# A change to a kernel

A Trainium2 kernel in Tile. Each change is traced through the code before it is run; then its result is given, and at the end why.

## The inputs

From the reference program:

~~~python
D_MODEL = 1024
BATCH = 1
SEQ = 1024
DEPTH = 2
CONV_WIDTH_MIX = D_MODEL // 2
CONV_GROUPS = 8
CONV_K = 3
DIFF_HEADS = 4
DIFF_HEAD_DIM = 64
DIFF_WIDTH = DIFF_HEADS * 2 * DIFF_HEAD_DIM
IN_WIDTH = 3 * CONV_WIDTH_MIX + 3 * DIFF_WIDTH
SPLITS = [CONV_WIDTH_MIX, 2 * CONV_WIDTH_MIX, 3 * CONV_WIDTH_MIX,
          3 * CONV_WIDTH_MIX + DIFF_WIDTH, 3 * CONV_WIDTH_MIX + 2 * DIFF_WIDTH]
Q_BLOCK = 128
ROPE_THETA = 10000.0
SUBLN_EPS = 1e-5
RWKV_HEAD = 64
RWKV_HEADS = D_MODEL // RWKV_HEAD
LORA_DECAY = 64
LORA_AAA = 64
LORA_MV = 32
LORA_GATE = 160
GN_EPS = 64e-5
D_FF = 2816
FFN_CONV_K = 3
DN_ALPHA = (2 * DEPTH) ** 0.25
DN_BETA = (8 * DEPTH) ** -0.25
LN_EPS = 1e-5
N_EVEN = (DEPTH + 1) // 2
N_ODD = DEPTH // 2
kernel_name = 'hybrid_shortconv_diffattn_rwkv7_deepnorm'
~~~

The reference program's inputs, by name, type and shape:

~~~text
x: float32 [1, 1024, 1024]
ev_w_in: float32 [1, 1024, 3072]
ev_conv_w: float32 [1, 3, 512]
ev_lam_q1: float32 [1, 64]
ev_lam_k1: float32 [1, 64]
ev_lam_q2: float32 [1, 64]
ev_lam_k2: float32 [1, 64]
ev_subln_g: float32 [1, 128]
ev_w_out: float32 [1, 1024, 1024]
rw_mix: float32 [1, 6, 1024]
rw_w_r: float32 [1, 1024, 1024]
rw_w_k: float32 [1, 1024, 1024]
rw_w_v: float32 [1, 1024, 1024]
rw_w_o: float32 [1, 1024, 1024]
rw_w0: float32 [1, 1024]
rw_w1: float32 [1, 1024, 64]
rw_w2: float32 [1, 64, 1024]
rw_a0: float32 [1, 1024]
rw_a1: float32 [1, 1024, 64]
rw_a2: float32 [1, 64, 1024]
rw_g1: float32 [1, 1024, 160]
rw_g2: float32 [1, 160, 1024]
rw_k_k: float32 [1, 1024]
rw_k_a: float32 [1, 1024]
rw_r_k: float32 [1, 16, 64]
rw_gn_g: float32 [1, 1024]
rw_gn_b: float32 [1, 1024]
rw_v0: float32 [0, 1024]
rw_v1: float32 [0, 1024, 32]
rw_v2: float32 [0, 32, 1024]
ffn_w_up: float32 [2, 1024, 5632]
ffn_conv_w: float32 [2, 3, 5632]
ffn_conv_b: float32 [2, 5632]
ffn_w_down: float32 [2, 2816, 1024]
ln1_g: float32 [2, 1024]
ln1_b: float32 [2, 1024]
ln2_g: float32 [2, 1024]
ln2_b: float32 [2, 1024]
~~~

## The kernel

This version passes the check below. Parts that the changes do not touch are left out, as marked.

~~~python
import itertools
import math
from contextlib import ExitStack
import numpy as np
import concourse.bass as bass
import concourse.tile as tile
from concourse import mybir
from concourse._compat import with_exitstack
F32 = mybir.dt.float32
F32R = mybir.dt.float32r
AF = mybir.ActivationFunctionType
ALU = mybir.AluOpType
AX = mybir.AxisListType
P = 128
T = 1024
D = 1024
KT = D // P
FF = 2816
NC = FF // P
ALPHA = 4.0 ** 0.25
LN_EPS = 1e-5
GN_EPS = 64e-5
SUB_EPS = 1e-5
LAM_INIT = 0.8 - 0.6 * math.exp(-0.0)
DECAY_C = math.exp(-0.5)
NEG = -1.0e30
AHEAD = 1500
_cols = {}
_n = 0
for _name, _w in (
    ("conv", 12), ("subg", 1),
    ("f0w", 132), ("f0b", 44), ("f1w", 132), ("f1b", 44),
    ("mix", 48), ("w0", 8), ("a0", 8), ("kk", 8), ("ka", 8), ("rk", 8), ("gng", 8), ("gnb", 8),
    ("l0g", 8), ("l0b", 8), ("l1g", 8), ("l1b", 8), ("l2g", 8), ("l2b", 8),
):
    _cols[_name] = (_n, _w)
    _n += _w
NPAR = _n
class Kern:
    def __init__(self, ctx, tc, ins, out):
        self.ctx, self.tc, self.nc = ctx, tc, tc.nc
        self.ins, self.out = ins, out
        nc = self.nc
        self.uid = 0
        self.pu = ctx.enter_context(tc.tile_pool(name="pu", bufs=40))
        self.pw = ctx.enter_context(tc.tile_pool(name="pw", bufs=6))
        self.pr = ctx.enter_context(tc.tile_pool(name="pr", bufs=2))
        self.ph = ctx.enter_context(tc.tile_pool(name="ph", bufs=2))
        self.ps = ctx.enter_context(tc.tile_pool(name="ps", bufs=4))
        self.pc = ctx.enter_context(tc.tile_pool(name="pc", bufs=1))
        self.pA = ctx.enter_context(tc.tile_pool(name="pA", bufs=2, space=bass.MemoryType.PSUM))
        self.pB = ctx.enter_context(tc.tile_pool(name="pB", bufs=4, space=bass.MemoryType.PSUM))
        self.pd = ctx.enter_context(tc.tile_pool(name="pd", bufs=1, space=bass.MemoryType.DRAM))
        self.par = self.pc.tile([P, NPAR], F32, name="par")
        nc.sync.dma_start(self.par, ins["par"])
        self.ident = self.pc.tile([P, P], F32, name="ident")
        nc.sync.dma_start(self.ident, ins["ident"])
        self.mhalf = self.pc.tile([P, 16], F32, name="mhalf")
        nc.vector.memset(self.mhalf, -0.5)
    def nm(self, s):
        self.uid += 1
        return f"{s}_{self.uid}"
    def U(self, s="u", dt=F32, shape=(P, 1024)):
        return self.pu.tile(list(shape), dt, tag="u", name=self.nm(s))
    def W(self, s="w", dt=F32R):
        return self.pw.tile([P, 1024], dt, tag="w", name=self.nm(s))
    def RAW(self, s="raw"):
        return self.pr.tile([P, 1024], F32, tag="raw", name=self.nm(s))
    def H(self, s="h"):
        return self.ph.tile([P, 512], F32, tag="h", name=self.nm(s))
    def S(self, w, s="s", tag=None, bufs=None):
        kw = {"bufs": bufs} if bufs else {}
        return self.ps.tile([P, w], F32, tag=tag or f"s{w}", name=self.nm(s), **kw)
    def A(self, s="psA"):
        return self.pA.tile([P, 1024], F32, tag="A", name=self.nm(s))
    def B(self, s="psB"):
        return self.pB.tile([P, 512], F32, tag="B", name=self.nm(s))
    def pc_(self, name, i=0):
        o, w = _cols[name]
        return self.par[:, o + i:o + i + 1]
    def split(self, raw, hi, lo):
        self.nc.scalar.copy(hi, raw)
        self.nc.vector.tensor_sub(lo, raw, hi.bitcast(F32))
    def load_split(self, src, alloc, s="w"):
        raw = self.RAW()
        self.nc.sync.dma_start(raw, src)
        hi, lo = alloc(s + "h", F32R), alloc(s + "l", F32R)
        self.split(raw, hi, lo)
        return hi, lo
    def mm3(self, ps, ah, al, bh, bl, first, last):
        nc = self.nc
        nc.tensor.matmul(ps, ah, bh, start=first, stop=False)
        nc.tensor.matmul(ps, ah, bl, start=False, stop=False)
        nc.tensor.matmul(ps, al, bh, start=False, stop=last)
    def split_half(self, src, s="x"):
        t = self.U(s, F32R)
        self.nc.scalar.copy(t[:, :512], src)
        self.nc.vector.tensor_sub(t[:, 512:], src, t[:, :512].bitcast(F32))
        return t
    def col_tile(self, ps, wh, wl, xs, h):
        for kt in range(KT):
            ks = slice(kt * P, kt * P + P)
            x = xs[h][kt]
            self.mm3(ps, wh[:, ks], wl[:, ks], x[:, :512], x[:, 512:], kt == 0, kt == KT - 1)
    def ln_stats(self, r):
        nc = self.nc
        st = self.S(12, "bst")
        for j in range(2):
            nc.vector.bn_stats(st[:, j * 6:j * 6 + 6], r[:, j * 512:j * 512 + 512])
        mv = self.S(2, "mv")
        nc.vector.bn_aggr(mv, st)
        rs = self.S(1, "rstd")
        nc.gpsimd.tensor_scalar(rs, mv[:, 1:2], 1.0, LN_EPS, ALU.mult, ALU.add)
        nc.gpsimd.tensor_tensor(rs, rs, self.mhalf[:, 0:1], op=ALU.pow)
        return mv, rs
    def ln_norm(self, r):
        mv, rs = self.ln_stats(r)
        self.nc.vector.tensor_scalar(r, r, mv[:, 0:1], rs, ALU.subtract, ALU.mult)
        return r
    def bc_row(self, src_row, scale=None):
        t = self.U("bc")
        self.nc.sync.dma_start(t, src_row.broadcast_to([P, D]))
        if scale is not None:
            self.nc.gpsimd.tensor_scalar(t, t, scale, 0.0, ALU.mult, ALU.add)
        return t
    def ln_affine(self, dst, z, gbc, bbc, eng):
        eng.tensor_tensor(dst, z, gbc, op=ALU.mult)
        eng.tensor_tensor(dst, dst, bbc, op=ALU.add)
    def to_channels(self, zs, half, gname, bname, xs=None, xf=None):
        nc = self.nc
        hs = slice(half * 512, half * 512 + 512)
        for kt in range(KT):
            ps = self.B("tp")
            for j in range(4):
                nc.tensor.transpose(ps[:, j * P:j * P + P], zs[j][:, kt * P:kt * P + P], self.ident)
            dst = xf[kt][:, hs] if xf is not None else self.H("xfull")
            nc.scalar.activation(dst, ps, AF.Identity, bias=self.pc_(bname, kt), scale=self.pc_(gname, kt))
            if xs is not None:
                x = self.U("x", F32R)
                nc.vector.tensor_copy(x[:, :512], dst)
                nc.vector.tensor_sub(x[:, 512:], dst, x[:, :512].bitcast(F32))
                xs[half].append(x)
    def ffn(self, l, xs, acc, tail):
        nc = self.nc
        wup, wdn = self.ins["wup"], self.ins["wdn"]
        groups = [list(range(2 * i, 2 * i + 2)) for i in range(9)] + [[18, 19, 20, 21]]
        bname, wname = f"f{l}b", f"f{l}w"
        for gi, grp in enumerate(groups):
            gt, wd = [], []
            for c in grp:
                wd.append(self.load_split(wdn[l, c], self.U, "wd"))
                cv = []
                for part in range(2):
                    ct = part * NC + c
                    wh, wl = self.load_split(wup[l, ct], self.W, "wu")
                    ps = self.A("up")
                    for h in range(2):
                        self.col_tile(ps[:, h * 512:h * 512 + 512], wh, wl, xs, h)
                    cc = self.U("cv")
                    nc.scalar.activation(cc, ps, AF.Identity, bias=self.pc_(bname, ct), scale=self.pc_(wname, 88 + ct))
                    nc.vector.scalar_tensor_tensor(cc[:, 1:], ps[:, :T - 1], self.pc_(wname, 44 + ct), cc[:, 1:], ALU.mult, ALU.add)
                    nc.vector.scalar_tensor_tensor(cc[:, 2:], ps[:, :T - 2], self.pc_(wname, ct), cc[:, 2:], ALU.mult, ALU.add)
                    if part == 0:
                        nc.scalar.activation(cc, cc, AF.Silu)
                    cv.append(cc)
                nc.vector.tensor_mul(cv[1], cv[0], cv[1])
                gh, gl = self.U("gh", F32R), self.U("gl", F32R)
                self.split(cv[1], gh, gl)
                gt.append((gh, gl))
            last = gi == len(groups) - 1
            n = len(grp)
            for t in range(8):
                tsl = slice(t * P, t * P + P)
                for dh in range(2):
                    ds_ = slice(dh * 512, dh * 512 + 512)
                    ps = self.B("dn")
                    for i in range(n):
                        self.mm3(ps, gt[i][0][:, tsl], gt[i][1][:, tsl], wd[i][0][:, ds_], wd[i][1][:, ds_], i == 0, i == n - 1)
                    nc.vector.tensor_add(acc[t][:, ds_], acc[t][:, ds_], ps)
                if last:
                    tail(t, acc[t])
    def make_tail(self, gi, bi, row, mode):
        nc = self.nc
        res = {"acc": [], "z": []}
        if mode == "out":
            res["g"], res["b"] = self.bc_row(row[0]), self.bc_row(row[1])
        else:
            res["g"], res["b"] = self.bc_row(row[0], ALPHA), self.bc_row(row[1], ALPHA)
        def tail(t, r):
            z = self.ln_norm(r)
            if mode == "out":
                o = self.U("o")
                self.ln_affine(o, z, res["g"], res["b"], nc.vector if t >= 5 else nc.gpsimd)
                nc.sync.dma_start(self.out[t * P:t * P + P, :], o)
                return
            if t == 0:
                if mode == "hl":
                    res["xs"] = [[], []]
                else:
                    res["xf"] = [self.U("xf") for _ in range(KT)]
            res["z"].append(z)
            an = self.U("acc")
            self.ln_affine(an, z, res["g"], res["b"], nc.gpsimd)
            if mode == "f32":
                nc.sync.dma_start(res["spill"][t], an)
            else:
                res["acc"].append(an)
            if t % 4 == 3:
                zs = res["z"][t - 3:t + 1]
                self.to_channels(zs, t // 4, gi, bi, res.get("xs"), res.get("xf"))
        return tail, res
    def out_proj(self, w, yhl, resid, tail):
        nc = self.nc
        ws = [self.load_split(w[kt], self.W if kt < 3 else self.U, "wo") for kt in range(KT)]
        for t in range(8):
            r = self.U("res")
            nc.sync.dma_start(r, resid[t])
            for dh in range(2):
                ds_ = slice(dh * 512, dh * 512 + 512)
                ps = self.B("op")
                for kt in range(KT):
                    yh, yl = yhl(kt, t)
                    self.mm3(ps, yh, yl, ws[kt][0][:, ds_], ws[kt][1][:, ds_], kt == 0, kt == KT - 1)
                tail(t, r, dh, ps)
    def mixer0(self):
        nc, ins = self.nc, self.ins
        xs = [[], []]
        for kt in range(KT):
            raw = self.RAW()
            nc.sync.dma_start(raw, ins["xT"][kt])
            for h in range(2):
                xs[h].append(self.split_half(raw[:, h * 512:h * 512 + 512]))
        cosT = self.U("cos")
        sinT = self.U("sin")
        mneg = self.pc.tile([P, P], F32, tag="sq", name="mneg")
        ones = self.pc.tile([P, 1], F32, name="ones")
        nc.sync.dma_start(cosT, ins["cosT"])
        nc.sync.dma_start(sinT, ins["sinT"])
        nc.sync.dma_start(mneg, ins["mneg"])
        nc.vector.memset(ones, 1.0)
        subg = self.pc.tile([P, 1], F32, name="subg")
        nc.gpsimd.tensor_scalar(subg, self.pc_("subg"), 1.0 - LAM_INIT, 0.0, ALU.mult, ALU.add)
        lamt = self.H("lam")
        lamv = lamt[:, 0:256].rearrange("p (a b) -> p a b", b=64)
        nc.sync.dma_start(lamv, ins["lam"].broadcast_to([P, 4, 64]))
        lam = self.pc.tile([P, 4], F32, name="lam")
        lp = lamt[:, 256:384].rearrange("p (a b) -> p a b", b=64)
        nc.vector.tensor_mul(lp[:, 0, :], lamv[:, 0, :], lamv[:, 1, :])
        nc.vector.tensor_mul(lp[:, 1, :], lamv[:, 2, :], lamv[:, 3, :])
        nc.vector.tensor_reduce(lam[:, 0:2], lp, axis=AX.X, op=ALU.add)
        nc.scalar.activation(lam[:, 0:2], lam[:, 0:2], AF.Exp)
        nc.vector.tensor_sub(lam[:, 2:3], lam[:, 0:1], lam[:, 1:2])
        nc.vector.tensor_scalar(lam[:, 3:4], lam[:, 2:3], 1.0, LAM_INIT, ALU.mult, ALU.add)
        win = ins["win"]
        qk = {}
        vt = {}
        ya, yb = [None] * 4, [None] * 4
        def proj_half(w, h):
            ps = self.B("pj")
            self.col_tile(ps, w[0], w[1], xs, h)
            return ps
        def qk_unit(hd, which):
            w = self.load_split(win[12 + which * 4 + hd], self.W, "wq")
            f, rot = self.U("qf"), self.U("qr")
            for h in range(2):
                ps = proj_half(w, h)
                nc.scalar.activation(f[:, h * 512:h * 512 + 512], ps, AF.Copy, scale=0.125 if which == 0 else 1.0)
                yield
            for b in range(2):
                nc.sync.dma_start(rot[b * 64:b * 64 + 32, :], f[b * 64 + 32:b * 64 + 64, :])
                nc.sync.dma_start(rot[b * 64 + 32:b * 64 + 64, :], f[b * 64:b * 64 + 32, :])
            nc.vector.tensor_mul(f, f, cosT)
            nc.vector.tensor_mul(rot, rot, sinT)
            nc.vector.tensor_add(f, f, rot)
            hi, lo = self.U("qh", F32R), self.U("ql", F32R)
            self.split(f, hi, lo)
            qk[hd, which] = (hi, lo)
            yield
        def v_unit(hd):
            w = self.load_split(win[20 + hd], self.W, "wv")
            f = self.U("vf")
            for h in range(2):
                ps = proj_half(w, h)
                nc.scalar.copy(f[:, h * 512:h * 512 + 512], ps)
                yield
            hi, lo = self.U("vh", F32R), self.U("vl", F32R)
            for h in range(2):
                ps = self.B("vt")
                for j in range(4):
                    t = h * 4 + j
                    nc.tensor.transpose(ps[:, j * P:j * P + P], f[:, t * P:t * P + P], self.ident)
                hs = slice(h * 512, h * 512 + 512)
                nc.scalar.copy(hi[:, hs], ps)
                nc.vector.tensor_sub(lo[:, hs], ps, hi[:, hs].bitcast(F32))
            vt[hd] = (hi, lo)
            yield
        def conv_unit(ct):
            w = self.load_split(win[4 + ct], self.W, "wc")
            c = self.U("cc")
            for h in range(2):
                ps = proj_half(w, h)
                nc.scalar.copy(c[:, h * 512:h * 512 + 512], ps)
                yield
            w = self.load_split(win[8 + ct], self.W, "wc")
            u = self.U("cu")
            for h in range(2):
# ... lines 307 to 312 left out
            nc.vector.scalar_tensor_tensor(c[:, 2:], u[:, :T - 2], self.pc_("conv", ct), c[:, 2:], ALU.mult, ALU.add)
            w = self.load_split(win[ct], self.W, "wc")
            for h in range(2):
                ps = proj_half(w, h)
# ... lines 317 to 320 left out
        def softmax_tile(hd, i, ats, sub):
            L = (i + 1) * P
# ... lines 323 to 341 left out
            nc.vector.tensor_mul(rz[:, 1:2], rz[:, 1:2], lam[:, 3:4])
            nc.vector.tensor_scalar(pm[1][:, :L], pm[1][:, :L], rz[:, 1:2], None, ALU.mult)
            nc.vector.scalar_tensor_tensor(pm[0][:, :L], pm[0][:, :L], rz[:, 0:1], pm[1][:, :L], ALU.mult, ALU.subtract)
            for g in range((i + 4) // 4):
                n = min(4, i + 1 - g * 4)
                ps = self.B("at")
                for j in range(n):
                    nc.tensor.transpose(ps[:, j * P:j * P + P], pm[0][:, (g * 4 + j) * P:(g * 4 + j + 1) * P], self.ident)
                psv = ps.rearrange("p (j q) -> p j q", q=P)[:, :n, :]
                hv = ats[0][g].rearrange("p (j q) -> p j q", q=256)[:, :n, sub * P:sub * P + P]
                lv = ats[1][g].rearrange("p (j q) -> p j q", q=256)[:, :n, sub * P:sub * P + P]
                nc.scalar.copy(hv, psv)
                nc.vector.tensor_sub(lv, psv, hv.bitcast(F32))
        def attention(hd, pump):
            ot = self.U("ot")
            yb[hd] = ot
            for qp in range(4):
                ng = (2 * qp + 1) // 4 + 1
                ats = ([self.U("ath", F32R) for _ in range(ng)], [self.U("atl", F32R) for _ in range(ng)])
                for sub in range(2):
                    softmax_tile(hd, 2 * qp + sub, ats, sub)
                    pump()
                vh, vl = vt[hd]
                ps = self.B("oT")
                nj = 2 * qp + 2
                for j in range(nj):
                    o = 0 if j < nj - 1 else P
                    js = slice(j * P, j * P + P)
                    g, b = j // 4, (j % 4) * 256
                    self.mm3(ps[:, o:256], vh[:, js], vl[:, js], ats[0][g][:, b + o:b + 256], ats[1][g][:, b + o:b + 256], j == 0, j == nj - 1)
                nc.scalar.copy(ot[:, qp * 256:qp * 256 + 256], ps[:, :256])
            sq = self.U("sq")
            nc.scalar.activation(sq, ot, AF.Square)
            ps = self.B("ss")
            for t in range(8):
                nc.tensor.matmul(ps[:, t:t + 1], sq[:, t * P:t * P + P], ones, start=True, stop=True)
            rs = self.S(8, "rs")
            nc.vector.tensor_scalar(rs, ps[:, :8], 1.0 / P, SUB_EPS, ALU.mult, ALU.add)
            nc.gpsimd.tensor_tensor(rs, rs, self.mhalf[:, :8], op=ALU.pow)
            for h in range(2):
                ps = self.B("rb")
                for j in range(4):
                    t = h * 4 + j
                    nc.tensor.transpose(ps[:, j * P:j * P + P], rs[:, t:t + 1].broadcast_to([P, P]), self.ident)
                hs = slice(h * 512, h * 512 + 512)
                nc.vector.scalar_tensor_tensor(ot[:, hs], ot[:, hs], subg, ps, ALU.mult, ALU.mult)
        def seq(*gens):
            for g in gens:
                yield from g
        def run_all(g):
            for _ in g:
                pass
        run_all(seq(qk_unit(0, 0), qk_unit(0, 1), v_unit(0)))
        for hd in range(4):
            if hd < 3:
                fill = seq(qk_unit(hd + 1, 0), qk_unit(hd + 1, 1), v_unit(hd + 1), conv_unit(hd))
            else:
                fill = seq(conv_unit(3))
            attention(hd, lambda: (next(fill, None), next(fill, None)))
            run_all(fill)
        return self.token_operand(ya + yb)
    def token_operand(self, fs):
        ys = [[self.split_half(f[:, h * 512:h * 512 + 512], "y") for f in fs] for h in range(2)]
        def get(kt, t):
            y, o = ys[t // 4][kt], (t % 4) * P
            return y[:, o:o + P], y[:, 512 + o:512 + o + P]
        return get
    def rwkv(self, xf):
        nc, ins = self.nc, self.ins
        pc, pd = self.pc, self.pd
        par = self.par
        mixo = _cols["mix"][0]
        der = pc.tile([P, 80], F32, name="der")
        nc.vector.tensor_scalar(der[:, 0:48], par[:, mixo:mixo + 48], -1.0, 1.0, ALU.mult, ALU.add)
        for i, n in enumerate(("w0", "a0", "ka")):
            o = _cols[n][0]
            nc.vector.tensor_scalar(der[:, 48 + 8 * i:56 + 8 * i], par[:, o:o + 8], 0.5, 0.0, ALU.mult, ALU.add)
        nc.vector.tensor_scalar(der[:, 72:80], der[:, 64:72], -1.0, 1.0, ALU.mult, ALU.add)
        onem = lambda i: der[:, i:i + 1]
        hw0, ha0, hka, omk = (lambda c: der[:, 48 + c:49 + c]), (lambda c: der[:, 56 + c:57 + c]), (lambda c: der[:, 64 + c:65 + c]), (lambda c: der[:, 72 + c:73 + c])
        ind = pc.tile([P, 2], F32, name="ind")
        nc.sync.dma_start(ind, ins["ind"])
        blk = pc.tile([P, P], F32, tag="sq", name="blk")
        nc.sync.dma_start(blk, ins["blk"])
        msk = pc.tile([P, P], F32, name="msk")
        nc.sync.dma_start(msk, ins["msk"])
        gc = pc.tile([P, 2, 2, 2, 16], F32, name="gc")
        gateS = [pd.tile([4, P, T], F32, name=f"gateS{i}") for i in range(2)]
        rTS = [pd.tile([P, T], F32, name=f"rTS{i}") for i in range(8)]
        boS = [pd.tile([P, T], F32, name=f"boS{i}") for i in range(8)]
        xfS = [pd.tile([P, T], F32, name=f"xfS{i}") for i in range(8)]
        for kt in range(KT):
            nc.sync.dma_start(xfS[kt], xf[kt])
        bvS = [pd.tile([4, P, T], F32, name=f"bvS{i}") for i in range(2)]
        vS = [pd.tile([8, P, 512], F32, name=f"vS{i}") for i in range(2)]
        kS = [[pd.tile([4, P, 2, 512], F32, name=f"kS{q}_{i}") for i in range(2)] for q in range(4)]
        def variant(i, kt, x=None, h=None, eng=None):
            xm = self.U("xm")
            x = xf[kt] if x is None else x
            o, n = (0, T) if h is None else (h * 512, 512)
            nc.scalar.activation(xm[:, :n], x[:, o:o + n], AF.Identity, scale=onem(i * 8 + kt))
            f = 0 if o else 1
            (eng or nc.vector).scalar_tensor_tensor(xm[:, f:n], x[:, o + f - 1:o + n - 1], self.pc_("mix", i * 8 + kt), xm[:, f:n], ALU.mult, ALU.add)
            return xm
        def ahead(items, make, n=2):
            made = []
            for j in range(len(items) + n):
                if j < len(items):
                    made.append(make(items[j]))
                if j >= n:
                    yield items[j - n], made[j - n]
        def split2(src):
            t = self.U("xv", F32R)
            nc.vector.tensor_copy(t[:, :512], src)
            nc.vector.tensor_sub(t[:, 512:], src, t[:, :512].bitcast(F32))
            return t
        def spread(i, src=None):
            xs = [[], []]
            def make(kt):
                x = None
                if src is not None:
                    x = self.U("xf")
                    nc.sync.dma_start(x, src[kt])
                return variant(i, kt, x)
            for kt, xm in ahead(range(KT), make):
                for h in range(2):
                    xs[h].append(split2(xm[:, h * 512:h * 512 + 512]))
                yield
            return xs
        def lora1(steps):
            lws, pss = {}, {}
            for i, js in steps:
                for j in js:
                    lws[j] = self.W("lw", F32)
                    nc.sync.dma_start(lws[j], ins["lo1"][j])
                    pss[j] = [self.B("lo") for _ in range(2)]
            yield
            for kt, xms in ahead(range(KT), lambda kt: [variant(i, kt) for i, _ in steps]):
                for (i, js), xm in zip(steps, xms):
                    for j in js:
                        for h in range(2):
                            nc.tensor.matmul(pss[j][h], lws[j][:, kt * P:kt * P + P], xm[:, h * 512:h * 512 + 512], start=kt == 0, stop=kt == KT - 1)
                yield
            return pss
# ... lines 486 to 488 left out
        def loras():
            pss = yield from lora1([(5, (2, 3))])
            gf, gf2, tmp = self.U("gf"), self.U("gf2"), self.U("gtmp", F32R)
            for j, g in ((2, gf), (3, gf2)):
                for h in range(2):
                    nc.scalar.activation(g[:, h * 512:h * 512 + 512], pss[j][h], AF.Tanh, scale=0.5)
                nc.vector.tensor_scalar(g, g, 0.5, 0.5, ALU.mult, ALU.add)
            self.split(gf, gah, gal)
            nc.vector.tensor_copy(tmp, gf2)
            nc.vector.tensor_copy(gst, gf2)
            nc.vector.tensor_sub(gst[32:64, :], gf2[32:64, :], tmp[32:64, :].bitcast(F32))
            yield
            pss = yield from lora1([(1, (0,)), (4, (1,))])
            th = self.U("th")
            for h in range(2):
# ... lines 504 to 509 left out
        def project(xs, w, evac):
            for ct in range(8):
                wh, wl = self.load_split(w[ct], self.W, "wp")
                ps = self.A("pr")
                for h in range(2):
                    self.col_tile(ps[:, h * 512:h * 512 + 512], wh, wl, xs, h)
                    if h == 0:
                        yield
                evac(ct, ps)
                yield
        def drain(gen, n=1000):
            for _ in range(n):
                try:
                    next(gen)
                except StopIteration as e:
                    return e.value
        def r_evac(ct, ps):
            f = self.U("rT")
            nc.scalar.copy(f, ps)
            nc.sync.dma_start(rTS[ct], f)
        xs = [[], []]
        for h in range(2):
            for kt, xm in ahead(range(KT), lambda kt: variant(0, kt, h=h)):
                xs[h].append(split2(xm[:, :512]))
        lo = loras()
        for _ in project(xs, ins["wr"], r_evac):
            drain(lo, 1)
            drain(lo, 1)
        drain(lo)
        xs = drain(spread(2))
        w2a = self.load_split(ins["lo2"][2], self.W, "g2")
        raw = self.RAW()
        nc.sync.dma_start(raw, ins["lo2"][3])
        w2b, tmp = self.W("g2b"), self.W("g2t")
        nc.scalar.copy(tmp, raw)
        nc.scalar.copy(w2b[0:64, :], raw[0:64, :])
        nc.vector.tensor_sub(w2b[64:96, :], raw[64:96, :], tmp[64:96, :].bitcast(F32))
        for ct in range(8):
            cs = slice(ct * P, ct * P + P)
# ... lines 549 to 558 left out
        def lora2_w(j, lo_first):
            raw = self.RAW()
            nc.sync.dma_start(raw, ins["lo2"][j])
            st, tmp = self.U("l2s", F32R), self.U("l2t", F32R)
            hi, lo = (slice(64, 128), slice(0, 64)) if lo_first else (slice(0, 64), slice(64, 128))
            nc.scalar.copy(tmp, raw)
            nc.scalar.copy(st[hi, :], raw[hi, :])
            nc.vector.tensor_sub(st[lo, :], raw[lo, :], tmp[lo, :].bitcast(F32))
            return st
        w2s = lora2_w(0, False)
# ... lines 569 to 575 left out
        half = lambda h: slice(h * 64, h * 64 + 64)
        def lora2(st, rows, hi, cs):
            pss = []
            for h in range(2):
                hs = slice(h * 512, h * 512 + 512)
                ps = self.B("l2")
                nc.tensor.matmul(ps, st[:, cs], hi[:, hs], start=True, stop=False)
                nc.tensor.matmul(ps, st[rows, cs], hid[rows, hs], start=False, stop=True)
                pss.append(ps)
            return pss
# ... lines 586 to 650 left out
        def k_step(ct, psk):
            if ct == 7:
                xv.append(drain(spread(3, xfS)))
            if parts:
                drain(parts[-1])
            parts.append(k_evac(ct, psk))
            drain(parts[-1], 1)
        for j, _ in enumerate(project(xs, ins["wk"], k_step)):
            if j % 2 == 0 and parts:
                drain(parts[-1], 1)
        drain(parts[-1])
        def v_evac(ct, ps):
            f = self.U("vT")
# ... lines 664 to 680 left out
        ST = pc.tile([P, 2, 256], F32, name="ST")
        nc.gpsimd.memset(ST, 0.0)
        YS = [[pd.tile([P, 1024], F32, name=f"YS{q}_{i}") for i in range(2)] for q in range(4)]
        mbc = [msk[:, j * 64:j * 64 + 64].rearrange("p (o b t) -> p o b t", o=1, b=1).broadcast_to([P, 2, 2, 64]) for j in range(2)]
        Z = [self.W("z", F32) for _ in range(2)]
        for z in Z:
            nc.gpsimd.memset(z, 0.0)
        def prepare1(q, g, u):
            XS, AR, BKT = [], [], []
            tD = pd.tile([2, 32, 32, 32], F32, name=self.nm("tD"))
# ... lines 691 to 724 left out
            G = self.U("G")
# ... lines 726 to 729 left out
            R = self.W("R", F32)
# ... lines 731 to 745 left out
            tT = pd.tile([2, 32, 16, 2, 32], F32, name=self.nm("tT"))
            tU = pd.tile([32, 32, 32], F32, name=self.nm("tU"))
# ... lines 748 to 752 left out
        def prepare2(q, g, u):
            XS, tT, tU = u["XS"], u["tT"], u["tU"]
            TT = self.U("TT")
# ... lines 756 to 766 left out
            pm = self.H("pm")
            lo = [slice(64 * s, 64 * s + 32) for s in range(2)]
            hi = [slice(64 * s + 32, 64 * s + 64) for s in range(2)]
            for h in range(16):
                for s in range(2):
                    a = XS[s][:, h * 64:h * 64 + 64]
                    nc.tensor.matmul(pt[hi[s], h * 32:h * 32 + 32], a[lo[s], 32:64], a[lo[s], 0:32], start=True, stop=True)
            for s in range(2):
                nc.vector.tensor_copy(pm[hi[s], :].rearrange("p (h j a) -> p h j a", a=2, j=16), pt[hi[s], :512].rearrange("p (h a j) -> p h j a", a=2, j=16))
            yield
            pt = self.B("mg")
            for h in range(16):
                for s in range(2):
                    nc.tensor.matmul(pt[lo[s], h * 32:h * 32 + 32], pm[hi[s], h * 32:h * 32 + 32], TT[hi[s], h * 64 + 32:h * 64 + 64], start=True, stop=True)
            for s in range(2):
                nc.scalar.copy(tv[lo[s], :, 32:64], pt[lo[s], :].rearrange("p (h t) -> p h t", t=32))
            yield
            XV = []
            RB = self.U("rb")
# ... lines 786 to 797 left out
        def chunks(work, pump):
            ps_ = self.A("sq")
            po_ = self.B("po")
            at = []
            for w, (i, c) in enumerate(work):
                (q, g), u = units[i], U_[i]
                if c == 0:
                    u["O"] = self.U("O")
                    for s in range(2):
                        nc.scalar.copy(u["XV"][s][half(s), 0:256], ST[half(s), g, :])
                at.append((q, g, u, c, ps_[:, w * 512:w * 512 + 512], po_[:, w * 256:w * 256 + 256]))
            xss = []
            with hot():
                for q, g, u, c, ps, po in at:
                    for n, s, F, o, _ in heads:
                        nc.tensor.matmul(ps[F, n * 64:n * 64 + 64], u["XS"][s][:, o + c * 64:o + c * 64 + 64], u["XV"][s][:, c * 256 + n * 64:c * 256 + n * 64 + 64], start=True, stop=True)
                    xs = self.S(256, "xs")
                    nc.scalar.copy(xs, ps[:, 0:256])
                    xss.append(xs)
            for w, (q, g, u, c, ps, po) in enumerate(at):
                for n, s, F, _, _ in heads:
                    nc.tensor.matmul(po[F, n * 64:n * 64 + 64], u["RB"][F, n * 256 + c * 64:n * 256 + c * 64 + 64], u["XV"][s][F, c * 256 + n * 64:c * 256 + n * 64 + 64], start=w == 0 and n == 0, stop=False)
            pump()
            with hot():
                for (q, g, u, c, ps, po), xs in zip(at, xss):
                    for n, s, F, o, _ in heads:
                        nc.tensor.matmul(ps[F, 256 + n * 64:320 + n * 64], u["TT"][F, o + c * 64:o + c * 64 + 64], xs[F, n * 64:n * 64 + 64], start=True, stop=True)
                    for s in range(2):
                        nc.scalar.copy(u["XV"][s][half(s), c * 256:c * 256 + 256], ps[half(s), 256:512])
            pump()
            with hot():
                for q, g, u, c, ps, po in at:
                    if q == 3 and c == 3:
                        continue
                    for n, s, F, _, o in heads:
                        nc.tensor.matmul(ps[F, n * 64:n * 64 + 64], u["BKT"][s][:, o + c * P:o + c * P + 64], u["XV"][s][:, c * 256 + n * 64:c * 256 + n * 64 + 64], start=True, stop=True)
                    sm = self.S(256, "sm")
                    nc.vector.tensor_add(sm, ps[:, 0:256], ST[:, g, :])
                    gv = lambda F: gc[F, g, :, :, 4 * q + c:4 * q + c + 1].rearrange("p a h o -> p (a h) o").broadcast_to([F.stop - F.start, 4, 64])
                    v4 = lambda ap: ap.rearrange("p (n v) -> p n v", v=64)
                    if c < 3:
                        for s in range(2):
                            F = half(s)
                            nc.vector.tensor_tensor(v4(u["XV"][s][F, c * 256 + 256:c * 256 + 512]), v4(sm[F, :]), gv(F), op=ALU.mult)
                    eng = nc.gpsimd if c < 3 else nc.vector
                    eng.tensor_tensor(v4(ST[:, g, :]), v4(sm), gv(slice(0, P)), op=ALU.mult)
            pump()
            for w, (q, g, u, c, ps, po) in enumerate(at):
                for n, s, F, o, _ in heads:
                    nc.tensor.matmul(po[F, n * 64:n * 64 + 64], u["AR"][s][:, o + c * 64:o + c * 64 + 64], u["XV"][s][:, c * 256 + n * 64:c * 256 + n * 64 + 64], start=False, stop=w == len(at) - 1 and n == 3)
            for q, g, u, c, ps, po in at:
                nc.scalar.copy(u["O"][:, c * 256:c * 256 + 256], po)
            pump()
        def finish(q, g, O):
            bv, gt = self.RAW("bv"), self.RAW("gt")
            for t, src in ((bv, bvS), (gt, gateS)):
                nc.sync.dma_start(t.rearrange("p (i t) -> p i t", i=4), src[g][:, :, q * 256:q * 256 + 256].rearrange("i p t -> p i t"))
            Ov = O.rearrange("p (h v) -> p h v", v=64)
            mu = self.S(16, "gmu")
            nc.vector.tensor_reduce(mu, Ov, axis=AX.X, op=ALU.add)
            nc.vector.tensor_scalar(mu, mu, 1.0 / 64, None, ALU.mult)
            bc = lambda t: t.rearrange("p (h o) -> p h o", o=1).broadcast_to([P, 16, 64])
            nc.gpsimd.tensor_tensor(Ov, Ov, bc(mu), op=ALU.subtract)
            yield
            Y = self.W("Y", F32)
            nc.scalar.activation(Y, O, AF.Square)
            vr = self.S(16, "gvr")
            nc.vector.tensor_reduce(vr, Y.rearrange("p (h v) -> p h v", v=64), axis=AX.X, op=ALU.add)
            nc.vector.tensor_scalar(vr, vr, 1.0 / 64, GN_EPS, ALU.mult, ALU.add)
            nc.gpsimd.tensor_tensor(vr, vr, self.mhalf, op=ALU.pow)
            nc.gpsimd.tensor_tensor(Ov, Ov, bc(vr), op=ALU.mult)
            yield
            for i in range(2):
                pt = self.B("yt")
                for c in range(4):
                    nc.tensor.transpose(pt[:, c * P:c * P + P], O[:, c * 256 + i * P:c * 256 + i * P + P], self.ident)
                for s in range(2):
                    pr = 2 * s + i
                    kt = 4 * g + pr
                    nc.scalar.activation(Y[:, pr * 256:pr * 256 + 256].rearrange("p (c t) -> p c t", t=64), pt.rearrange("p (c s t) -> p c s t", s=2, t=64)[:, :, s, :],
                                         AF.Identity, scale=self.pc_("gng", kt), bias=self.pc_("gnb", kt))
                yield
            nc.gpsimd.tensor_tensor(Y, Y, bv, op=ALU.add)
            nc.gpsimd.tensor_tensor(Y, Y, gt, op=ALU.mult)
            nc.sync.dma_start(YS[q][g], Y)
            yield
        units = [(q, g) for q in range(4) for g in range(2)]
        n_u = len(units)
        U_ = [{} for _ in range(n_u)]
        none = iter(())
        p1 = lambda i: prepare1(*units[i], U_[i]) if i < n_u else none
        p2 = lambda i: prepare2(*units[i], U_[i]) if i < n_u else none
        def chain(*gens):
            for gen in gens:
                yield from gen
        second = p2(0)
        pre = chain(p1(0), itertools.islice(second, 3), p1(1), second)
        vgen = project(xv[0], ins["wv"], v_evac)
        for ct in range(8):
            drain(vgen, 1)
            drain(pre, 2)
            drain(vgen, 1)
            drain(pre, 1)
        drain(vgen)
        drain(pre)
        tail = none
        for i in range(n_u + 1):
            g1, g2, tl = p1(i + 2), p2(i + 1), tail
            count = [0]
            def pump():
                p = count[0]
                count[0] += 1
                if p in (0, 4, 5, 6):
                    drain(g2, 1)
                drain(g1, 1)
                if p in (0, 2, 4, 5, 7):
                    drain(tl, 1)
            for h in range(2):
                chunks(([(i - 1, 2 + h)] if i else []) + ([(i, h)] if i < n_u else []), pump)
            drain(tl)
            drain(g2)
            drain(g1)
            tail = finish(*units[i - 1], U_[i - 1]["O"]) if i else none
        drain(tail)
        hl = [[self.load_split(YS[q][g], self.U, "yh") for g in range(2)] for q in range(4)]
        def get(kt, t):
            h, l = hl[t // 2][kt // 4]
            o = (kt % 4) * 256 + (t % 2) * P
            return h[:, o:o + P], l[:, o:o + P]
        return get
def build(tc, ins, out, stop=None):
    with ExitStack() as ctx:
        k = Kern(ctx, tc, ins, out)
        nc = k.nc
        def res_tail(alpha, tail):
            def f(t, r, dh, ps):
                ds_ = slice(dh * 512, dh * 512 + 512)
                nc.vector.scalar_tensor_tensor(r[:, ds_], r[:, ds_], alpha, ps, ALU.mult, ALU.add)
                if dh == 1:
                    tail(t, r)
            return f
        y0 = k.mixer0()
        tail, r0 = k.make_tail("l0g", "l0b", (ins["lng"][0:1, :], ins["lnb"][0:1, :]), "hl")
        x = ins["x"]
        k.out_proj(ins["wout"], y0, [x[t * P:t * P + P, :] for t in range(8)], res_tail(ALPHA, tail))
        if stop == "m0":
            for t in range(8):
                nc.sync.dma_start(out[t * P:t * P + P, :], r0["acc"][t])
            return
        if stop == "f0":
            tail, r1 = k.make_tail("l1g", "l1b", (ins["lng"][1:2, :], ins["lnb"][1:2, :]), "out")
            k.ffn(0, r0["xs"], r0["acc"], tail)
            return
        tail, r1 = k.make_tail("l1g", "l1b", (ins["lng"][1:2, :], ins["lnb"][1:2, :]), "f32")
        r1["spill"] = [k.pd.tile([P, D], F32, name=f"resS{t}") for t in range(8)]
        k.ffn(0, r0["xs"], r0["acc"], tail)
        y1 = k.rwkv(r1["xf"])
        tail, r2 = k.make_tail("l2g", "l2b", (ins["lng"][2:3, :], ins["lnb"][2:3, :]), "hl")
        k.out_proj(ins["wo"], y1, r1["spill"], res_tail(1.0, tail))
        if stop == "m1":
            for t in range(8):
                nc.sync.dma_start(out[t * P:t * P + P, :], r2["acc"][t])
            return
        tail, _ = k.make_tail(None, None, (ins["lng"][3:4, :], ins["lnb"][3:4, :]), "out")
        k.ffn(1, r2["xs"], r2["acc"], tail)
def pack(inputs):
    f = {n: np.asarray(v) for n, v in inputs.items()}
    o = {}
    x = f["x"][0]
    o["x"] = np.ascontiguousarray(x)
    o["xT"] = np.ascontiguousarray(x.T).reshape(KT, P, T)
    def cols(w):
        n = w.shape[1] // P
        return np.ascontiguousarray(w.reshape(KT, P, n, P).transpose(2, 1, 0, 3)).reshape(n, P, KT * P)
    o["win"] = cols(f["ev_w_in"][0])
    o["wout"] = np.ascontiguousarray(f["ev_w_out"][0]).reshape(KT, P, D)
    o["wup"] = np.stack([cols(f["ffn_w_up"][l]) for l in range(2)])
    o["wdn"] = np.ascontiguousarray(f["ffn_w_down"]).reshape(2, NC, P, D)
    for n, s in (("wr", "rw_w_r"), ("wk", "rw_w_k"), ("wv", "rw_w_v")):
        o[n] = cols(f[s][0])
    o["wo"] = np.ascontiguousarray(f["rw_w_o"][0]).reshape(KT, P, D)
    def lo1(w, reps):
        w = np.concatenate([w] * reps, axis=1)
        w = np.concatenate([w, w[:, :P - w.shape[1]]], axis=1) if w.shape[1] < P else w
        return np.ascontiguousarray(w.reshape(KT, P, P).transpose(1, 0, 2)).reshape(P, KT * P)
    g1, g2 = f["rw_g1"][0], f["rw_g2"][0]
    o["lo1"] = np.stack([lo1(f["rw_w1"][0], 2), lo1(f["rw_a1"][0], 2), lo1(g1[:, :P], 1), lo1(g1[:, P:], 4)])
    o["lo2"] = np.stack([np.concatenate([f["rw_w2"][0]] * 2), np.concatenate([f["rw_a2"][0]] * 2), g2[:P],
                         np.concatenate([g2[P:]] * 4)])
    par = np.zeros((P, NPAR), np.float32)
    def put(name, a):
        a = np.asarray(a).reshape(-1, P).T
        c, w = _cols[name]
        assert a.shape[1] == w, (name, a.shape)
        par[:, c:c + w] = a
    put("conv", f["ev_conv_w"][0])
    put("subg", f["ev_subln_g"][0])
    for l in range(2):
        put(f"f{l}w", f["ffn_conv_w"][l])
        put(f"f{l}b", f["ffn_conv_b"][l])
    put("mix", f["rw_mix"][0])
    for n, s in (("w0", "rw_w0"), ("a0", "rw_a0"), ("kk", "rw_k_k"), ("ka", "rw_k_a"), ("rk", "rw_r_k"),
                 ("gng", "rw_gn_g"), ("gnb", "rw_gn_b")):
        put(n, f[s][0])
    lng = np.stack([f["ln1_g"][0], f["ln2_g"][0], f["ln1_g"][1], f["ln2_g"][1]])
    lnb = np.stack([f["ln1_b"][0], f["ln2_b"][0], f["ln1_b"][1], f["ln2_b"][1]])
    o["lng"], o["lnb"] = lng, lnb
    for i in range(3):
        put(f"l{i}g", lng[i])
        put(f"l{i}b", lnb[i])
    o["par"] = par
    o["lam"] = np.stack([f["ev_lam_q1"][0], f["ev_lam_k1"][0], f["ev_lam_q2"][0], f["ev_lam_k2"][0]])[None]
    o["ident"] = np.eye(P, dtype=np.float32)
    pw = (10000.0 ** (np.arange(0, 64, 2) / 64.0)).astype(np.float32)
    inv = np.float32(1.0) / pw
    ang = (np.arange(T, dtype=np.float32)[:, None] * inv[None, :]).astype(np.float64)
    c, s = np.cos(ang).astype(np.float32).T, np.sin(ang).astype(np.float32).T
    o["cosT"] = np.ascontiguousarray(np.concatenate([c, c, c, c]))
    o["sinT"] = np.ascontiguousarray(np.concatenate([-s, s, -s, s]))
    i = np.arange(P)
    o["mneg"] = np.where(i[None, :] <= i[:, None], 0.0, NEG).astype(np.float32)
    o["ind"] = (i[:, None] // 64 == np.arange(2)[None, :]).astype(np.float32)
    o["blk"] = (i[:, None] // 64 == i[None, :] // 64).astype(np.float32)
    s_, t_ = i[:, None] % 64, i[None, :] % 64
    o["msk"] = np.where(i[None, :] < 64, s_ < t_, s_ <= t_).astype(np.float32)
    o["cmask"] = (np.arange(T)[None, :] % 64 != 0).astype(np.float32)
    return {n: np.ascontiguousarray(v) for n, v in o.items()}
def kernel(**inputs):
    import concourse.bacc as bacc
    from concourse.bass_utils import run_bass_kernel_spmd
    arrays = pack(inputs)
    nc = bacc.Bacc("TRN2", target_bir_lowering=False, num_devices=1)
    ins = {n: nc.dram_tensor(n, a.shape, mybir.dt.from_np(a.dtype), kind="ExternalInput").ap() for n, a in arrays.items()}
    out = nc.dram_tensor("out", (T, D), F32, kind="ExternalOutput").ap()
    with tile.TileContext(nc, schedule_with_timeline_sim=True) as tc:
        build(tc, ins, out)
    r = run_bass_kernel_spmd(nc, [arrays], core_ids=[0])
    return r.results[0]["out"].reshape(1, T, D)
~~~

## The check

Each version is built for the chip and then run in the instruction-level simulator with its race detector on. The run must end, and the outputs must be finite and agree with the reference within bounds. A version can fail by a data race, a semaphore race, a deadlock, NaN or inf, wrong values, a read of memory that it has not written, or a refusal by the build. The simulator fills memory that was never written with NaN and refuses most reads of bytes that still belong to an earlier tile. Tile gives a tile its slot at its first write; tiles of one tag take their slots in the order in which the code first writes them, while other ready work may be reordered; a deadlock over slots is found when the kernel is built. The race detector takes semaphore waits and drains, with what follows from them, as order. Queue order serves between TensorE's matmuls and transposes, except in the row-tile case below; on another engine it does not order a compute instruction's write after an earlier compute instruction's read, whatever the distance. It also counts as data races, when nothing orders them, two engines on one PSUM bank and 32-partition quadrant, reads included; two matmuls from different row tiles of one tiling mode into one bank and quadrant; and two Pool instructions in which different Q7 cores both read or both write the same 16 partitions, the cores being counted from each operand's start partition. A wait on an engine's compute instruction covers its earlier compute instructions. Most reads of SBUF or PSUM bytes last written under another tensor's name are refused, padding included.

## Change 1, to the kernel above

~~~diff
--- before.py
+++ after.py
@@ -209,9 +209,10 @@
                 zs = res["z"][t - 3:t + 1]
                 self.to_channels(zs, t // 4, gi, bi, res.get("xs"), res.get("xf"))
         return tail, res
-    def out_proj(self, w, yhl, resid, tail):
+    def out_proj(self, w, yhl, resid, tail, in_w=3):
         nc = self.nc
-        ws = [self.load_split(w[kt], self.W if kt < 3 else self.U, "wo") for kt in range(KT)]
+        ws = [self.load_split(w[kt], self.W if kt < in_w else self.U, "wo") for kt in range(KT)]
+        yield
         for t in range(8):
             r = self.U("res")
             nc.sync.dma_start(r, resid[t])
@@ -222,6 +223,7 @@
                     yh, yl = yhl(kt, t)
                     self.mm3(ps, yh, yl, ws[kt][0][:, ds_], ws[kt][1][:, ds_], kt == 0, kt == KT - 1)
                 tail(t, r, dh, ps)
+            yield
     def mixer0(self):
         nc, ins = self.nc, self.ins
         xs = [[], []]
@@ -406,7 +408,7 @@
             y, o = ys[t // 4][kt], (t % 4) * P
             return y[:, o:o + P], y[:, 512 + o:512 + o + P]
         return get
-    def rwkv(self, xf):
+    def rwkv(self, xf, then):
         nc, ins = self.nc, self.ins
         pc, pd = self.pc, self.pd
         par = self.par
@@ -900,6 +902,19 @@
             drain(pre, 1)
         drain(vgen)
         drain(pre)
+        hl = {}
+        def get(kt, t):
+            q, g = t // 2, kt // 4
+            if (q, g) not in hl:
+                hi, lo = self.U("yh", F32R), self.U("yl", F32R)
+                raw = lo.bitcast(F32)
+                nc.sync.dma_start(raw, YS[q][g])
+                self.split(raw, hi, lo)
+                hl[q, g] = hi, lo
+            h, l = hl[q, g]
+            o = (kt % 4) * 256 + (t % 2) * P
+            return h[:, o:o + P], l[:, o:o + P]
+        after = then(get)
         tail = none
         for i in range(n_u + 1):
             g1, g2, tl = p1(i + 2), p2(i + 1), tail
@@ -912,19 +927,21 @@
                 drain(g1, 1)
                 if p in (0, 2, 4, 5, 7):
                     drain(tl, 1)
+                if i == n_u and p == 4:
+                    drain(after, 1)
             for h in range(2):
                 chunks(([(i - 1, 2 + h)] if i else []) + ([(i, h)] if i < n_u else []), pump)
+                if i == n_u - 1 and h == 0:
+                    drain(after, 1)
             drain(tl)
             drain(g2)
             drain(g1)
             tail = finish(*units[i - 1], U_[i - 1]["O"]) if i else none
+        for _ in range(5):
+            drain(tail, 1)
+            drain(after, 1)
         drain(tail)
-        hl = [[self.load_split(YS[q][g], self.U, "yh") for g in range(2)] for q in range(4)]
-        def get(kt, t):
-            h, l = hl[t // 2][kt // 4]
-            o = (kt % 4) * 256 + (t % 2) * P
-            return h[:, o:o + P], l[:, o:o + P]
-        return get
+        drain(after)
 def build(tc, ins, out, stop=None):
     with ExitStack() as ctx:
         k = Kern(ctx, tc, ins, out)
@@ -939,7 +956,8 @@
         y0 = k.mixer0()
         tail, r0 = k.make_tail("l0g", "l0b", (ins["lng"][0:1, :], ins["lnb"][0:1, :]), "hl")
         x = ins["x"]
-        k.out_proj(ins["wout"], y0, [x[t * P:t * P + P, :] for t in range(8)], res_tail(ALPHA, tail))
+        for _ in k.out_proj(ins["wout"], y0, [x[t * P:t * P + P, :] for t in range(8)], res_tail(ALPHA, tail)):
+            pass
         if stop == "m0":
             for t in range(8):
                 nc.sync.dma_start(out[t * P:t * P + P, :], r0["acc"][t])
@@ -951,9 +969,12 @@
         tail, r1 = k.make_tail("l1g", "l1b", (ins["lng"][1:2, :], ins["lnb"][1:2, :]), "f32")
         r1["spill"] = [k.pd.tile([P, D], F32, name=f"resS{t}") for t in range(8)]
         k.ffn(0, r0["xs"], r0["acc"], tail)
-        y1 = k.rwkv(r1["xf"])
-        tail, r2 = k.make_tail("l2g", "l2b", (ins["lng"][2:3, :], ins["lnb"][2:3, :]), "hl")
-        k.out_proj(ins["wo"], y1, r1["spill"], res_tail(1.0, tail))
+        r2 = {}
+        def mix_out(get):
+            tail, res = k.make_tail("l2g", "l2b", (ins["lng"][2:3, :], ins["lnb"][2:3, :]), "hl")
+            yield from k.out_proj(ins["wo"], get, r1["spill"], res_tail(1.0, tail), in_w=0)
+            r2.update(res)
+        k.rwkv(r1["xf"], mix_out)
         if stop == "m1":
             for t in range(8):
                 nc.sync.dma_start(out[t * P:t * P + P, :], r2["acc"][t])
~~~

### Trace

1. The diff, hunk by hunk.
- `out_proj` becomes a generator with `in_w`; one yield after the weights, one per token tile.
- `rwkv(self, xf, then)`: new argument.
- Before the unit loop: `get` now loads lazily, two "u" tiles per (q, g), with `raw = lo.bitcast(F32)` as DMA target; `after = then(get)`.
- Loop: `drain(after, 1)` at i = 7 after h = 0, and at i = 8, p = 4. After the loop: five alternations of `tail` and `after`, then both are drained. The eager `hl` is removed.
- `build`: layer 0's `out_proj` is exhausted by a `for`; `mix_out` wraps `make_tail` and `out_proj(..., in_w=0)` and fills `r2`.

2. Do the generators run to their ends? Layer 0 exhausts its own. `after` takes one step at i = 7 (two `bc_row` tiles, 16 weight tiles), one at i = 8, p = 4 (t = 0), five in the alternation (t = 1 to 5), and the final `drain(after)` emits t = 6 and 7, after which `r2.update(res)` runs. ffn 1 therefore finds `xs` and `acc`. `pump` is called outside `with hot()`, so the inserted work gets no special context.

3. Does any read of YS precede its write in the code? At the end of trip i, `tail` is finish(i-1), drained in trip i+1. At i = 8, t = 0 reads YS[0][0] and YS[0][1], from units 0 and 1, finished by trip 3. t = 2 and 3 read units 2 and 3; t = 4 and 5 read units 4 and 5. finish(5) is drained during trip 7. t = 6 needs units 6 and 7: finish(6) is drained in trip 8; finish(7) has five yields, the fifth after `nc.sync.dma_start(YS[q][g], Y)`. The alternation makes five `drain(tail, 1)` calls, so that DMA is traced before t = 6. The Trainium skill's DMA page says that a DMA reading what another wrote needs its completion semaphore; Tile tracks these pool tiles as RAW dependencies and emits that wait.

4. Is the in-place split legal? The DMA writes all 1024 columns of `lo` as F32, source and destination both F32, so no cast arises on the sync queue. `scalar.copy(hi, raw)` reads it; `tensor_sub(lo, raw, hi.bitcast(F32))` reads and writes the same addresses element for element. The RAW edge from the DMA and the WAR edge between the Scalar read and the Vector write come from the same tile. The overlap is exact, with two SBUF inputs, so no 2-port split applies. The last writer of `lo` has dtype F32R. The tensor's name does not change under a bitcast.

5. RAW slots (2). In trip 7, p = 0, finish(5) takes `bv` and `gt`, both slots, and keeps them until its final adds, which are traced after the weights' `load_split`. Could the weights block that? finish(5) needs W, B and S tiles and its existing O, but no new "u" tile and no weight. The weight raws wait; the other ready work proceeds. Then eight raws pass through, and finish(6)'s pair follows them in tag order. This needs all 16 weight tiles to find "u" slots without finish(6) completing.

6. "u" slots around trip 7. XS, AR, BKT, XV, TT, RB and O of units 6 and 7 are held, with the O of unit 5. The allocations inside `prepare1` and `prepare2` are partly left out; at two tiles each for the first four a unit holds 11, so 22 + 1 + 18 = 41 against 40. The excess clears without the weights: finish(5) frees its O, and `chunks` with (6,3) frees unit 6 apart from O. Neither first-writes a "u" tile; (7,0) already took O at h = 0. Afterwards 11 + 1 + 18 = 30, so finish(6) can get its RAW pair.

7. Trip 8, p = 4. t = 0 adds one `r`, four hl tiles and one `an`: 30 + 6 = 36. PSUM: `po_` holds one B slot until the end of the chunk; the two "op" tiles use others and are released by the residual add, which needs nothing from `po_`. finish(6)'s `yt` tiles queue behind them without a cycle.

8. "u" slots later, constants 18.
- t = 3: acc 4, z 4, hl for q1 4, x 8, O of unit 7: 39.
- t = 5: acc 6, z 2, x 8, hl 4: 38.
- t = 6: `r` makes 39, and the first tile of q3 makes 40; the remaining three wait for q2's tiles, freed after t = 5's matmuls, already traced. After `an`: 18 + 7 + 3 + 8 + 4 = 40.
- t = 7: `r` is a 41st tile. What must free a slot?

9. That last question is the tightest. The candidates are the weights and q3's hl tiles, last read by t = 7's matmuls. Those write `ps = self.B("op")` from hl (loaded at t = 6) and `ws`; they do not read `r`. `self.nc.sync.dma_start(r, resid[t])` is first in code but no producer for them, and two B slots suffice for dh = 0 and 1. The matmuls run, 20 tiles are released, and `r`, `an` and the eight x tiles of half 1 follow. The full pool stalls `r` but closes no cycle.

10. Other tags. W loses three weight pairs. S widths 12, 2 and 1 belong to `ln_stats` and do not meet widths 16 and 256. H "xfull" is produced and consumed within each kt. No new SBUF tag appears.

11. PSUM banks and Pool. "op" matmuls use full K = 128 in their own bank, with start at kt = 0; `po_`'s open group sits in another tile, and two live tiles never share a bank. `ln_affine` on GpSimd uses operands that all start at partition 0, so each core stays on its own partitions.

12. Values: weights, residual spill, alpha 1.0 and index arithmetic in `get` are as before; only the timing and the holding tiles change.

13. Weighing: no certain fault was found. The riskiest access is t = 7's `r` with the pool at 40 of 40, closed by the matmul line, which needs `ps`, hl and `ws` only. Residual risk lies in the slot count of the omitted preparation lines and in the builder's handling of a DMA into a bitcast F32R tile. The forecast is that the version passes.

Verdict before the run: it passes the check (chance of passing: 79 in 100).

### Result

The version passed the check.

## Why change 1 passed

A near version deadlocked:

~~~text
DeadlockException: Deadlock detected!
Tile raw_2217_15403 (needed by I-15404, InstDMACopy from kernel.py::86) is waiting for a slot of tag 'raw' of pool 'pr' (bufs=2); all of that tag's slots are held by bv_2205_15326, gt_2206_15327.
If the tiles on a line above must be live at the same time, raise bufs= for their tag or give some of them another tag.
  line 1049, in kernel: with tile.TileContext(nc, schedule_with_timeline_sim=True) as tc:
~~~

From that version to this one:

~~~diff
--- before.py
+++ after.py
@@ -907,5 +907,9 @@
             q, g = t // 2, kt // 4
             if (q, g) not in hl:
-                hl[q, g] = self.load_split(YS[q][g], self.U, "yh")
+                hi, lo = self.U("yh", F32R), self.U("yl", F32R)
+                raw = lo.bitcast(F32)
+                nc.sync.dma_start(raw, YS[q][g])
+                self.split(raw, hi, lo)
+                hl[q, g] = hi, lo
             h, l = hl[q, g]
             o = (kt % 4) * 256 + (t % 2) * P
~~~

The tightest place is trip i = 8, p = 4, where t = 0 is emitted while `finish(6)` is half traced. In `pump`, `drain(tl, 1)` at p = 0, 2 and 4 has traced its `bv`/`gt` loads and its first `yt`. Its second `yt` and the final `Y`, `bv`, `gt` operations come later in the code.

The near version called `load_split` inside `get`, which takes a tile of tag `raw` (`bufs=2`). Names counted from `bv_2205`: gt 2206, gmu 2207, sm 2208, Y 2209, gvr 2210, sq 2211, po 2212, xs 2213, yt 2214, res 2215, op 2216, then `raw_2217`. That is exactly the tile the message names, with `bv_2205` and `gt_2206` holding both slots.

The message stops there. The rest of the cycle is inferred from the code and from the slot rule stated with the check (first writes in code order within a tag). The second `yt` must follow `op` in tag "B", `op` needs `hl`, `hl` needs `raw`, and `raw` needs `bv` or `gt` released, either of which waits for that `yt`.

Here `raw = lo.bitcast(F32)` stages the load in a "u" tile, so `op` needs no `raw` slot. The weights still use `raw` at i = 7, but no `op` is traced until t = 0, so `finish(5)` can complete.

On a chip. No chip run of this version is shown, and a pass in the simulator leaves that open.

The trace in hindsight. Steps 5 and 9 test the slots well: 5 the `raw` queue behind `finish(5)`, 9 the full "u" pool. Step 4 notes the in-place staging, but no step asks what `raw` would have done at t = 0, the near version's fault.

Step 7 is false in "finish(6)'s `yt` tiles queue behind them": one `yt` is traced before `op`, since `drain(tl, 1)` precedes `drain(after, 1)` at p = 4; only the second follows. Its "without a cycle" looks only at how the "op" tiles are released, not at what they wait for; it holds because `hl` no longer uses `raw`.

The count of 41 in step 6 rests on left-out preparation lines. The pass settles both doubts left in step 13, the slot count and the bitcast DMA, for build and simulator only.

To carry over. When a generator's loads are interleaved with another generator that holds every slot of a small tag, check whether the holder's release needs a later tile of some second tag, queued behind a tile that waits for those loads.
